# A change to a kernel

A Trainium2 kernel in Tile for eight cores. Each change is traced through the code before it is run; then its result is given, and at the end why.

## The inputs

From the reference program:

~~~python
D_MODEL = 2048
BATCH = 1
SEQ = 128
DEPTH = 1
DEC_BATCH = 1
DEC_SEQ = 512
PAST_LEN = 256
GRID_W = 64
N_HEADS_A = 8
HEAD_K = 128
HEAD_V = 128
WIDTH_A = N_HEADS_A * HEAD_V
N_GROUPS_B = 8
GROUP_C = 128
WIDTH_B = N_GROUPS_B * GROUP_C
MIX_WIDTH = WIDTH_A + WIDTH_B
SGU_CHUNK = 128
DELTA_CHUNK = 64
SHORT_CONV = 5
FFN_CONV = 3
D_FF = 5632
N_MOD = 6
EPS = 1e-6
QK_WIDTH = N_HEADS_A * HEAD_K
QKV_WIDTH = 2 * QK_WIDTH + WIDTH_A
IN_OFFSETS = (QKV_WIDTH, QKV_WIDTH + WIDTH_A, QKV_WIDTH + WIDTH_A + 2 * N_HEADS_A,
              QKV_WIDTH + WIDTH_A + 4 * N_HEADS_A, QKV_WIDTH + WIDTH_A + 4 * N_HEADS_A + WIDTH_B)
P_IN = QKV_WIDTH + WIDTH_A + 4 * N_HEADS_A + 2 * WIDTH_B
kernel_name = "hybrid_gdn_gmlp_flow_step"
_first_inputs = setup_float32
_narrow_inputs = setup_float32
~~~

## The kernel

This version passes the check below. Parts that the changes do not touch are left out, as marked.

~~~python
from collections import deque
import ml_dtypes
import numpy as np
import concourse.bass as bass
from concourse import mybir
F32 = mybir.dt.float32
BF = mybir.dt.bfloat16
A = mybir.AluOpType
AF = mybir.ActivationFunctionType
AX = mybir.AxisListType.X
SP = {mybir.EngineType.SP}
ALLC = ("core_a", "core_b", "hbm")
GROUPS = [list(range(8))]
D = 2048
KT = 16
EPS = 1e-6
FF = 704
LEVELS = (1, 2, 4, 8, 16, 32, 64)
def input_shard_spec():
    return {
        "c": (None, ALLC),
        "c_ctx": (ALLC,),
# ... lines 23 to 37 left out
    ident = (p == f).astype(np.float32)
# ... lines 39 to 60 left out
def kernel(tc, ins, outs):
    nc = tc.nc
    te, ve, se, po, sy = nc.tensor, nc.vector, nc.scalar, nc.gpsimd, nc.sync
    def exchange(out, src, stream=None, **pat):
        with tc.collective(replica_groups=GROUPS, shared_outs=[out], sems=1, stream=stream) as cc:
            (recv,) = cc.sems
            inc = cc.remote_dma_broadcast_einops(out, src, remote_sem=recv, **pat)
            cc.wait_inc(recv, inc, acquire=[out])
    def gather(out, src, pattern="R p f -> S p R f", stream=None):
        exchange(out, src, stream, repeat=pattern)
    def alltoall(out, src, pattern="R p S f -> S p R f", stream=None):
        exchange(out, src, stream, rearrange=pattern)
    pid = nc.partition_id()
# ... lines 74 to 79 left out
    bg = bg_cm.__enter__()
    ps_cm = tc.psum_pool(name="ps", bufs=4)
    psp = ps_cm.__enter__()
    def at(kb, shape, dt, name, bufs=1):
        return bg.tile(shape, dt, name=name, offset=int(kb * 1024), bufs=bufs)
    def bank(tag="f", dt=F32):
        return psp.tile([128, 512 if dt == F32 else 1024], dt, name="ps_" + tag, tag=tag)
    ca = per.tile([128, 256], BF, name="ca")
    sy.dma_start(out=ca[:], in_=ca_d[:, :])
    ident, ones = ca[:, 0:128], ca[:, 128:256]
    stA, stB, stC, stD = (per.tile([128, 128], BF, name="st" + n) for n in "ABCD")
    for st_ in (stB, stA, stD, stC):
        ve.memset(st_[:], 0.0)
    def rows(ap):
        return ap.rearrange("(a p) -> a p", p=128)
    se.dma_start(out=stB[0:2, :], in_=rows(ins["c_ctx"][:]))
    se.dma_start(out=stB[2:4, :], in_=rows(ins["c"][0, :]))
    se.dma_start(out=stA[0:96, :], in_=rows(ins["b_ada"][0, :]))
    se.dma_start(out=stA[96:112, :], in_=rows(ins["norm1_w"][0, :]))
    se.dma_start(out=stA[112:114, :], in_=rows(ins["norm2_w"][0, :]))
    se.dma_start(out=stA[114:116, :], in_=rows(ins["final_norm_w"][:]))
# ... lines 101 to 105 left out
    wab = per.tile([128, KT, 32], BF, name="wab")
    NCB = 256 + 512 + 7 * 128
    cb = per.tile([128, NCB], BF, name="cb")
# ... lines 109 to 111 left out
    adb = per.tile([128, 2, 2], BF, name="adb")
# ... lines 113 to 115 left out
    st0 = per.tile([128, 2, 128], BF, name="st0")
    sguw = per.tile([128, 128], BF, name="sguw")
    sgub = per.tile([1, 128], BF, name="sgub")
    snw = per.tile([128, 128], BF, name="snw")
    xo = per.tile([128, 5, 256], BF, name="xo")
    ada2 = [at(56 + 8 * q, [128, 2, 2048], BF, f"ada2_{q}") for q in range(4)]
    wo = at(100, [128, KT, 256], BF, "wo")
    def load_x(i):
        sy.dma_start(out=xt[i][:], in_=ins["x_prompt"][0] if i == 0 else ins["x_sample"][0, (i - 1) * 128 : i * 128, :])
    def load_w(dst, col):
        sy.dma_start(out=dst, in_=w_in[:, :, bass.ds(col + pid * 128, 128)])
    mhalf = per.tile([128, 1], F32, name="mhalf")
    po.memset(mhalf[:], -0.5)
    epst = per.tile([128, 1], F32, name="epst")
    po.memset(epst[:], EPS)
    def rsqrt(out, src):
        return po.tensor_tensor(out, src, mhalf[0 : out.shape[0], :].to_broadcast([out.shape[0], out.shape[-1]]), op=A.pow)
    def rsqrt_act(out, src, scale):
        return se.activation(out, src, AF.Abs_reciprocal_sqrt, scale=scale, bias=epst[0 : out.shape[0], :])
    with tc.manual_schedule(engines=SP):
# ... lines 136 to 142 left out
    csil = per.tile([128, 2, 2], BF, name="csil")
# ... lines 144 to 146 left out
    colA = per.tile([128, 128], F32, name="colA")
    mods = per.tile([128, 96, 2], F32, name="mods")
    def ada_mm(wtile, lo, n, pm):
        for t in range(n):
            for k in range(2):
                te.matmul(
                    pm[:, (lo + t) * 2 : (lo + t) * 2 + 2],
                    lhsT=wtile[:, k, t * 128 : (t + 1) * 128],
                    rhs=csil[:, k, :],
                    start=k == 0,
                    stop=k == 1,
                )
    def mod_sum(lo, n, rec):
        o = mods[:, lo : lo + n].rearrange("p t v -> p (t v)")
        ve.tensor_reduce(o, rec.rearrange("p r f -> p f r"), axis=AX, op=A.add)
        ve.tensor_tensor(
            mods[:, lo : lo + n],
            mods[:, lo : lo + n],
            colA[:, lo : lo + n].unsqueeze(2).to_broadcast([128, n, 2]),
            op=A.add,
        )
    ssx = per.tile([128, 6], F32, name="ssx")
    rsx = per.tile([128, 6], F32, name="rsx")
    hT = at(0, [128, KT, 640], BF, "hT")
    hflat = hT[:].rearrange("p k t -> p (k t)")
    def ss_act(i, a, b, c):
        se.activation(hflat[:, i * D + a : i * D + b], xt[i][:, a:b], AF.Square, accum_out=ssx[:, c : c + 1])
    def ss_dve(i, a, b, c):
        ve.scalar_tensor_tensor(
            hflat[:, i * D + a : i * D + b], xt[i][:, a:b], 1.0, xt[i][:, a:b], A.mult, A.mult, accum_out=ssx[:, c : c + 1]
        )
    def rstd_x(i):
        ve.tensor_scalar(rsx[:, i : i + 1], ssx[:, i : i + 1], 1.0 / D, EPS, A.mult, A.add)
        rsqrt(rsx[:, i : i + 1], rsx[:, i : i + 1])
    def scale_x(i):
        ve.tensor_scalar(xt[i][:], xt[i][:], rsx[:, i : i + 1], None, A.mult)
    first = per.tile([1, 1], BF, name="first")
    first_f = per.tile([1, 1], F32, name="first_f")
    a1 = per.tile([128, 16, 2], F32, name="a1")
# ... lines 186 to 188 left out
    with tc.manual_schedule(engines={mybir.EngineType.DVE, mybir.EngineType.Activation}):
# ... lines 190 to 214 left out
    with tc.manual_schedule(engines=SP):
        load_w(wq[:, 1], 1024)
        sy.dma_start(out=wab[:], in_=w_in[:, :, 4096:4128])
        sy.dma_start(out=cb[:], in_=cb_d[:, :])
        sy.dma_start(out=adb[:, 0, :], in_=ins["a_log"][0].rearrange("d h -> (d h)").partition_broadcast(128))
        sy.dma_start(out=adb[:, 1, :], in_=ins["dt_bias"][0].rearrange("d h -> (d h)").partition_broadcast(128))
# ... lines 221 to 224 left out
        sy.dma_start(out=stD[15:16, :], in_=ins["gdn_norm_w"][:, :])
# ... lines 226 to 230 left out
        sy.dma_start(out=snw[:], in_=ins["sgu_norm_w"][0].partition_broadcast(128))
        sy.dma_start(out=sguw[:], in_=ins["sgu_w"][0, 0])
        sy.dma_start(out=sgub[:], in_=ins["sgu_b"][0])
        load_w(wt[:, 1], 3072)
        load_w(wu[:], 4128)
        sy.dma_start(out=st0[:, 0, :], in_=ins["state_fwd"][0, 0, 0])
        sy.dma_start(out=st0[:, 1, :], in_=ins["state_bwd"][0, 0, 0])
# ... lines 238 to 240 left out
        sy.dma_start(out=xo[:, 0, :], in_=ins["x_prompt"][0, :, bass.ds(pid * 256, 256)])
# ... lines 242 to 252 left out
        sy.dma_start(out=stC[90:99, h * 64 : h * 64 + 64], in_=fcw[:, bass.ds(base + 640 + pid * FF, 64)])
# ... lines 254 to 272 left out
    CH = (0, 1, 4, 2, 3)
    GR = ((0, 1), (1, 3), (3, 5))
# ... lines 275 to 278 left out
    ZT = []
# ... lines 280 to 290 left out
    XX = at(47.5, [128, 5, 2, 256], BF, "XX")
# ... lines 292 to 294 left out
    def small(name, dt=F32, shape=(128, 5, 2)):
        return per.tile(list(shape), dt, name=name)
    zm = per.tile([128, 7, 2, 128], BF, name="zm")
    wabs = per.tile([128, KT, 4], BF, name="wabs")
    abt = per.tile([128, 5, 4], F32, name="abt")
# ... lines 300 to 305 left out
    E = per.tile([128, 5, 4, 128], BF, name="E")
    colB = per.tile([128, 16], F32, name="colB")
    gnw = per.tile([128, 1], F32, name="gnw")
# ... lines 309 to 317 left out
    ja = per.tile([128, 128], BF, name="ja")
    jk = per.tile([128, 128], BF, name="jk")
    colC = per.tile([128, 110], F32, name="colC")
    i32 = per.tile([128, 32], BF, name="i32")
    m2 = per.tile([128, 128], F32, name="m2")
    mo = per.tile([128, 4, 2, 2], F32, name="mo")
    a2 = per.tile([128, 2, 2], F32, name="a2")
    sg = per.tile([128, 5, 128], BF, name="sg")
    gsv = at(149, [128, 5, 128], BF, "gsv")
    uT = at(150.25, [128, 640], BF, "uT")
    sst = per.tile([128, 5], F32, name="sst")
    rsv = per.tile([128, 5], F32, name="rsv")
    ssr = per.tile([128, 8, 5], F32, name="ssr")
    swT = per.tile([128, 128], BF, name="swT")
    obT = per.tile([128, 640], BF, name="obT")
    svn = at(152.75, [128, 5, 128], BF, "svn")
    idf = per.tile([128, 128], F32, name="idf")
    sso = per.tile([128, 5], F32, name="sso")
    rso = per.tile([128, 5], F32, name="rso")
    oaS = [per.tile([128, n], BF, name=f"oaS{q}") for q, n in enumerate((128, 256, 256))]
    og = per.tile([128, 5, 128], BF, name="og")
    Sb = per.tile([128, 2, 4, 128], BF, name="Sb")
    sto = per.tile([128, 2, 128], BF, name="sto")
    xoT = at(42.25, [128, 2, 640], BF, "xoT")
    nth = [0]
    def scratch():
        nth[0] += 1
        return at(44 + nth[0] % 3, [128, 256], F32, f"th{nth[0]}")
    def silu2(dst, src, n):
        for a in range(0, n, 256):
            b = min(n, a + 256)
            th = scratch()
            se.activation(th[:, 0 : b - a], src[:, a:b], AF.Tanh, scale=0.5)
            ve.scalar_tensor_tensor(dst[:, a:b], th[:, 0 : b - a], 1.0, src[:, a:b], A.add, A.mult)
    fills = deque()
    def fill(n):
        while n > 0 and fills:
            fills.popleft()()
            n -= 1
    def fill_project(w, evac_s, evac_p):
        box = {}
        def sample(k):
            if k == 0:
                box["s"] = bank("f")
            for kk in (k, k + 1):
                te.matmul(
                    box["s"][:], lhsT=w[:, kk, :], rhs=hT[:, kk, 128:640], start=kk == 0, stop=kk == KT - 1
                )
            if k == KT - 2:
                evac_s(box["s"][:])
        def prompt(k):
            if k == 0:
                box["p"] = bank("f")
            for kk in range(k, k + 8):
                te.matmul(
                    box["p"][:, 0:128], lhsT=w[:, kk, :], rhs=hT[:, kk, 0:128], start=kk == 0, stop=kk == KT - 1
                )
            if k == KT - 8:
                evac_p(box["p"][:, 0:128])
# ... lines 377 to 379 left out
    def fill_tokmajor(w, evac):
# ... lines 381 to 394 left out
        return [[lambda i=i, k=k: piece(i, k) for i in c for k in (0, 8)] for c in ((0,), (1, 2, 3, 4))]
    def conv_in(j):
        p_, s_ = fill_project(
            wq[:, j],
            lambda p: se.copy(xpad[:, j, 134:646], p),
            lambda p: ve.tensor_copy(xpad[:, j, 2:130], p),
        )
        fills.extend(p_ + s_)
    def conv5(dst, i, j):
        off = 0 if i == 0 else 132 + (i - 1) * 128
        for s in range(5):
            te.matmul(
                dst, lhsT=xpad[:, j, off + s : off + s + 128], rhs=dconv[:, j * 5 + s, :], start=s == 0, stop=s == 4
            )
    def cols(ap, m, par):
        return ap.rearrange("p (b t m) -> p b t m", t=2, m=m)[:, :, par, :]
    def cols2(ap, m, par):
        return ap.rearrange("p d (b t m) -> p d b t m", t=2, m=m)[:, :, :, par, :]
    def compact(ap, m):
        return ap.rearrange("p d (b m) -> p d b m", m=m)
    def ATt(i, d):
        return E[:, i, 2 * d, :]
    def XT(i, d):
        return XX[:, CH.index(i), d, (1 - d) * 128 : (1 - d) * 128 + 128]
    ET = mybir.EngineType
# ... lines 420 to 481 left out
    def conv_kq(c):
        i = CH[c]
        pc = bank("g")
        conv5(pc[:, 0:128], i, 0)
        conv5(pc[:, 128:256], i, 1)
        silu2(kq[:, i, :], pc, 256)
# ... lines 488 to 509 left out
    def norm_a(g):
        lo, hi = GR[g]
        for c in range(lo, hi):
            i = CH[c]
            se.activation(ja[:], kq[:, i, 0:128], AF.Square, accum_out=ssq[:, c, 0:1])
            ve.scalar_tensor_tensor(
                jk[:], kq[:, i, 128:256], 1.0, kq[:, i, 128:256], A.mult, A.mult, accum_out=ssq[:, c, 1:2]
            )
        rg = rqk[:, lo:hi].rearrange("p c a -> p (c a)")
        ve.tensor_scalar(rg, ssq[:, lo:hi].rearrange("p c a -> p (c a)"), 4.0 * EPS, None, A.add)
        return rsqrt(rg, rg)
    def norm_b(g):
        for c in range(*GR[g]):
            i = CH[c]
            ve.tensor_scalar(kn[:, i, :], kq[:, i, 128:256], rqk[:, c, 1:2], None, A.mult)
            ve.tensor_scalar(qn[:, i, :], kq[:, i, 0:128], rqk[:, c, 0:1], 128.0**-0.5, A.mult, A.mult)
            pT = bank("g", BF)
            te.transpose(pT[:, 0:128], qn[:, i, :], ident)
            te.transpose(pT[:, 128:256], kn[:, i, :], ident)
            se.copy(kqT[:, i, :], pT[:, 0:256])
    def norm_c(g):
        for c in range(*GR[g]):
            i = CH[c]
            pG = bank("g")
            te.matmul(pG[:, 0:256], lhsT=kqT[:, i, 128:256], rhs=kqT[:, i, :], start=True, stop=True)
            Ei = E[:, i].rearrange("p (d f) t -> p d (f t)", f=2)
            ve.tensor_tensor(Ei, pG[:, 0:256].unsqueeze(1).to_broadcast([128, 2, 256]), Ei, op=A.mult)
    conv_in(2)
    def conv_v(cs):
        p = bank("f")
        for n, i in enumerate(cs):
            conv5(p[:, n * 128 : (n + 1) * 128], i, 2)
        silu2(vv[:, cs[0] : cs[-1] + 1].rearrange("p c e -> p (c e)"), p, 128 * len(cs))
    fills.extend([lambda: conv_v((0,)), lambda: conv_v((1, 2)), lambda: conv_v((3, 4))])
    box2 = {}
    def ada_piece(q, h):
        if q == 0 and h == 0:
            box2["pm"] = bank("f")
        for t in range(8 * h, 8 * h + 8):
            for k in range(2):
                o = (q * 16 + t) * 2
                te.matmul(
                    box2["pm"][:, o : o + 2],
                    lhsT=ada2[q][:, k, t * 128 : (t + 1) * 128],
                    rhs=csil[:, k, :],
                    start=k == 0,
                    stop=k == 1,
                )
        if q == 3 and h == 1:
            ve.tensor_copy(m2[:], box2["pm"][:, 0:128])
    fills.extend([lambda q=q, h=h: ada_piece(q, h) for q in range(4) for h in range(2)])
    kdec = at(136, [128, 5, 2, 128], BF, "kdec")
# ... lines 562 to 564 left out
    def kbgs(g):
        for c in range(*GR[g]):
            for d in range(2):
                i = CH[c]
                po.tensor_scalar(kbg[:, i, d, :], kn[:, i, :], beg[:, i, d : d + 1], 0.0, A.mult, A.add)
    wup = {}
    def operands(c):
        i = CH[c]
        for d in range(2):
            po.tensor_scalar(vb[:, i, d, :], vv[:, i, :], beta[:, i, d : d + 1], 0.0, A.mult, A.add)
            po.tensor_scalar(kdec[:, i, d, :], kn[:, i, :], kdx[:, i, d : d + 1], 0.0, A.mult, A.add)
            if i:
                po.tensor_scalar(qdec[:, i, d, :], qn[:, i, :], egc[:, i, d : d + 1], 0.0, A.mult, A.add)
    def modulation():
        box2["mr2"] = at(20, [128, 8, 128], F32, "mr2")
        gather(box2["mr2"][:], m2[:])
        wup_src = ins["w_up"][0].rearrange("(t p) n -> p t n", p=128)
        for j in (3, 0, 1, 2):
            w_ = wup[j] = at(56 + 11 * j, [128, 4, 1408], BF, f"wup{j}")
            for o, c, n in ((0, 0, FF), (768, 5632, 640), (FF, 6272, 64)):
                sy.dma_start(
                    out=w_[:, :, o : o + n], in_=wup_src[:, 4 * j : 4 * j + 4, bass.ds(c + pid * FF, n)]
                )
    def ffn_conv_cols():
        pC_ = bank("g", BF)
        te.transpose(pC_[:, 0:128], stC[:], ident)
        ve.tensor_copy(colC[:], pC_[:, 0:110])
        for q in range(4):
            ve.tensor_copy(i32[32 * q : 32 * q + 32, :], ident[32 * q : 32 * q + 32, 32 * q : 32 * q + 32])
    fills.append(modulation)
    def evac_g(sl, p):
        n = (sl.stop - sl.start) * 128
        silu2(sg[:, sl].rearrange("p c e -> p (c e)"), p, n)
    def evac_sv(sl, p):
        se.activation(gsv[:, sl].rearrange("p c e -> p (c e)"), p, AF.Gelu_apprx_tanh)
        for i in range(sl.start, sl.stop):
            se.activation(ja[:], gsv[:, i, :], AF.Square, accum_out=sst[:, i : i + 1])
    def after_sv():
        gather(ssr[:], sst[:], stream="s")
    for part_ in fill_tokmajor(wt[:, 0], evac_sv):
        fills.extend(part_)
    fills.append(after_sv)
    g_p, g_s = fill_tokmajor(wt[:, 1], evac_g)
    u_p, u_s = fill_project(
        wu,
        lambda p: se.activation(uT[:, 128:640], p, AF.Gelu_apprx_tanh),
        lambda p: se.activation(uT[:, 0:128], p, AF.Gelu_apprx_tanh),
    )
# ... lines 613 to 639 left out
    def merge_b(li, m, g, p1):
# ... lines 641 to 660 left out
        XS = XX[:, lo:hi].rearrange("p c d (s f) -> p (c d) s f", s=2)
# ... lines 662 to 669 left out
    def sgu_a():
        ve.tensor_reduce(rsv[:], ssr[:].rearrange("p r f -> p f r"), axis=AX, op=A.add)
        ve.tensor_scalar(rsv[:], rsv[:], 1.0 / 1024, EPS, A.mult, A.add)
        rsqrt(rsv[:], rsv[:])
        pw_ = bank("f", BF)
        te.transpose(pw_[:, 0:128], sguw[:], ident)
        ve.tensor_copy(swT[:], pw_[:, 0:128])
    def sgu_b(ch):
        pmx = bank("f")
        n = len(ch) * 128
        c0 = ch[0] * 128
        for q, i in enumerate(ch):
            ve.scalar_tensor_tensor(svn[:, i, :], gsv[:, i, :], rsv[:, i : i + 1], snw[:], A.mult, A.mult)
            o = pmx[:, q * 128 : q * 128 + 128]
            te.matmul(o, lhsT=svn[:, i, :], rhs=swT[:], start=True, stop=False)
            te.matmul(o, lhsT=ones[0:1, :], rhs=sgub[:], start=False, stop=True)
        ve.tensor_tensor(obT[:, c0 : c0 + n], pmx[:, 0:n], uT[:, c0 : c0 + n], op=A.mult)
# ... lines 687 to 689 left out
    SETS = ((0, 128, 0), (128, 256, 1), (384, 256, 1))
    def out_mm(chunks, lo):
        po_ = bank("g")
        for c, i in enumerate(chunks):
            o = po_[:, c * 128 : (c + 1) * 128]
            n = 0
            for d in range(2):
                s = i - 1 if d == 0 else 4 - i
                if i > 0:
                    sb = st0[:, d, :] if s == 0 else Sb[:, d, s, :]
                    te.matmul(o, lhsT=qdT[:, i, d, :], rhs=sb, start=n == 0, stop=False)
                    n += 1
                te.matmul(o, lhsT=ATt(i, d), rhs=vn[:, i, d, :], start=n == 0, stop=d == 1)
                n += 1
            se.activation(ja[:], o, AF.Square, accum_out=sso[:, lo + c : lo + c + 1])
        return po_
    def out_gate(po_, chunks, lo):
        for c, i in enumerate(chunks):
            ve.scalar_tensor_tensor(
                og[:, lo + c, :], po_[:, c * 128 : (c + 1) * 128], rso[:, lo + c : lo + c + 1], sg[:, i, :], A.mult, A.mult
            )
    def out_a(chunks, lo):
        po_ = out_mm(chunks, lo)
        hi = lo + len(chunks)
        rsqrt_act(rso[:, lo:hi], sso[:, lo:hi], 1.0 / 128)
        out_gate(po_, chunks, lo)
    def out_b(chunks, lo, dst):
        pto = bank("g", BF)
        for c, i in enumerate(chunks):
            te.transpose(pto[:, c * 128 : (c + 1) * 128], og[:, lo + c, :], ident)
        ve.tensor_scalar(dst, pto[:, 0 : len(chunks) * 128], gnw[:], None, A.mult)
# ... lines 721 to 723 left out
    xm = [per.tile([128, 2, n], BF, name=f"xm{q}") for q, n in enumerate((130, 256, 256))]
    rsB, h2, sqs, wbanks, ssgs = {}, {}, {}, {}, {}
    def ob_part(si):
        N = SETS[si][1]
        for t in range(2):
            pb = wbanks[si, t] = bank("f")
            for r in range(8):
                te.matmul(
                    pb[:, 0:N], lhsT=wo[:, 8 + r, t * 128 : (t + 1) * 128], rhs=obg[si][:, r], start=r == 0, stop=False
                )
    def oa_part(si):
        c0, N, v = SETS[si]
        for t in range(2):
            pb = wbanks[si, t]
            for r in range(8):
                te.matmul(
                    pb[:, 0:N], lhsT=wo[:, r, t * 128 : (t + 1) * 128], rhs=oaG[si][:, r, :], start=False, stop=r == 7
                )
            xc = x1[:, t, c0 : c0 + N]
            ve.scalar_tensor_tensor(xc, pb[:, 0:N], mo[:, 0, t, v : v + 1], xoT[:, t, c0 : c0 + N], A.mult, A.add)
            if t == 0:
                se.mul(xm[si][:, t, 0:N], xc, a2[:, t, v : v + 1])
            else:
                ve.tensor_scalar(xm[si][:, t, 0:N], xc, a2[:, t, v : v + 1], None, A.mult)
        M = N + 2 if si == 0 else N
        h2[si] = at((154, 116.25, 108)[si], [128, 8, 2, M], BF, f"h2_{si}")
        gather(
            h2[si][:].rearrange("p r t f -> p r (t f)"),
            xm[si][:].rearrange("p t f -> p (t f)"),
            stream=("b", "a", "b")[si],
        )
        sqs[si] = at((148.5, 146.5, 147.5)[si], [128, 2, N], BF, f"sq{si}")
        se.activation(sqs[si][:], x1[:, :, c0 : c0 + N], AF.Square)
    def rstd_gather(si):
        nt = SETS[si][1] // 128
        pss = bank("g")
        for c in range(nt):
            for t in range(2):
                te.matmul(
                    pss[:, c : c + 1],
                    lhsT=sqs[si][:, t, c * 128 : (c + 1) * 128],
                    rhs=ones[:, 0:1],
                    start=t == 0,
                    stop=t == 1,
                )
        ssl = per.tile([128, nt], F32, name=f"ssl{si}")
        se.copy(ssl[:], pss[:, 0:nt])
        ssgs[si] = per.tile([128, 8, nt], F32, name=f"ssg{si}")
        gather(ssgs[si][:], ssl[:], stream=("s", "s", None)[si])
    def rstd_bcast(si):
        nt = SETS[si][1] // 128
        rsl = per.tile([128, nt], F32, name=f"rsl{si}")
        ve.tensor_reduce(rsl[:], ssgs[si][:].rearrange("p r f -> p f r"), axis=AX, op=A.add)
        rsqrt_act(rsl[:], rsl[:], 1.0 / D)
        pbc = bank("g")
        for c in range(nt):
            te.matmul(
                pbc[:, c * 128 : (c + 1) * 128],
                lhsT=rsl[:, c : c + 1].to_broadcast([128, 128]),
                rhs=idf[:],
                start=True,
                stop=True,
            )
        rsB[si] = at((34.5, 52.5, 53.5)[si], [128, nt * 128], F32, f"rsB{si}")
        ve.tensor_copy(rsB[si][:], pbc[:, 0 : nt * 128])
    biasC = per.tile([128, 11, 2], F32, name="biasC")
    padsP = at(158.25, [128, 11, 130], BF, "padsP")
    pd = {}
    def pgrid(ct):
        return pd["s"][:, ct, :].rearrange("p (r f) -> p r f", r=10)
    ORDER = (4, 9, 10, 0, 1, 2, 3, 5, 6, 7, 8)
    cnt = [0]
    def wcols(k, ct):
        o = ct * 128 if ct < 5 else 640 if ct == 10 else 768 + (ct - 5) * 128
        return wup[k // 4][:, k % 4, o : o + 128]
    def up(si, ct):
        N = SETS[si][1]
        M = N + 2 if si == 0 else N
        ps_ = bank("f" if ct % 2 else "g")
        for k in range(KT):
            te.matmul(
                ps_[:, 0:M], lhsT=wcols(k, ct), rhs=h2[si][:, k // 2, k % 2, :], start=k == 0, stop=k == KT - 1
            )
        cnt[0] += 1
        if si == 0:
            ve.tensor_copy(biasC[:, ct, :], ps_[:, 128:130])
            ts = at(169.25 + 0.5 * (cnt[0] % 4), [128, 128], F32, f"ts{cnt[0]}")
        else:
            ts = at(100 + cnt[0] % 4, [128, 256], F32, f"ts{cnt[0]}")
        ve.tensor_tensor(ts[:], ps_[:, 0:N], rsB[si][:], op=A.mult)
        if si == 0:
            se.activation(padsP[:, ct, 1:129], ts[:], AF.Identity, bias=biasC[:, ct, 0:1])
        else:
            se.activation(
                pgrid(ct)[:, 4 * si - 3 : 4 * si + 1, 1:65],
                ts[:].rearrange("p (r f) -> p r f", r=4),
                AF.Identity,
                bias=biasC[:, ct, 1:2],
            )
    dgp = at(24, [128, 11, 9, 32], BF, "dgp")
    pfills = deque()
    def pfill(n):
        while n > 0 and pfills:
            pfills.popleft()()
            n -= 1
    def diag(ct):
        if ct < 10:
            w_ = colC[:, 0:90].rearrange("p (h t c) -> p h t c", h=2, c=5)[:, ct // 5, :, ct % 5]
        else:
            w_ = colC[:, 90:99]
        po.tensor_tensor(
            dgp[:, ct],
            i32[:].unsqueeze(1).to_broadcast([128, 9, 32]),
            w_.unsqueeze(2).to_broadcast([128, 9, 32]),
            op=A.mult,
        )
    pfills.extend([lambda ct=ct: diag(ct) for ct in range(11)])
    def bcol(blocks, name):
        b = per.tile([128, 4], F32, name=name)
        def row(i):
            for cg, ct in blocks[i]:
                po.tensor_copy(
                    b[32 * cg : 32 * cg + 32, i : i + 1], colC[32 * i : 32 * i + 32, 99 + ct : 100 + ct]
                )
        pfills.extend([lambda i=i: row(i) for i in range(4)])
        return b
    TAIL = (
# ... lines 851 to 855 left out
    GATE = tuple(tuple((j, j) for j in range(4)) for _ in range(4))
    VAL = tuple(tuple((j, 5 + j) for j in range(4)) for _ in range(4))
# ... lines 858 to 860 left out
    held = deque()
    def slot(g, li, n=0):
        p1 = merge_a(li, LEVELS[li], g)
        flush()
        held.append((li, LEVELS[li], g, p1))
        fill(n)
    def flush():
        while held:
            merge_b(*held.popleft())
# ... lines 870 to 891 left out
    decays(3)
    fill(1)
    flush()
    kbgs(2)
    decays(4)
    norm_c(2)
    slot(0, 2, 2)
    for n, (g, li) in enumerate(
        ((1, 0), (2, 0), (0, 3), (1, 1), (2, 1), (0, 4), (1, 2), (2, 2), (0, 5), (1, 3), (2, 3), (0, 6), (1, 4))
    ):
        slot(g, li, 2 if n < 3 else 3)
        if 3 <= n <= 7:
            operands(n - 3)
        if n == 10:
            mod_sum(32, 64, box2["mr2"][:])
            ve.tensor_copy(mo[:], mods[:, 32:96].rearrange("p (m t) v -> p m t v", m=4)[:, :, bass.ds(pid * 2, 2), :])
            ve.scalar_tensor_tensor(
                a2[:], mo[:, 2], 1.0, colA[:, 112:114].unsqueeze(2).to_broadcast([128, 2, 2]), A.add, A.mult
            )
            ve.tensor_copy(xm[0][:, :, 128:130], mo[:, 1])
    for d in range(2):
        pv = bank("g")
# ... lines 914 to 916 left out
        else:
            se.copy(vn[:, 0, d, :], pv[:, 0:128])
    fill(max(0, len(fills) - n_late))
    slot(2, 4)
    pP = out_mm((0,), 0)
    ve.tensor_scalar(rso[:, 0:1], sso[:, 0:1], 1.0 / 128, EPS, A.mult, A.add)
    rsqrt(rso[:, 0:1], rso[:, 0:1])
    sgu_a()
    slot(1, 5, 2)
    out_gate(pP, (0,), 0)
    out_b((0,), 0, oaS[0][:])
    oaG[0] = at(162, [128, 8, 128], BF, "oaG0")
    gather(oaG[0][:], oaS[0][:], stream="a")
    sgu_b((0,))
    obg[0] = at(164.25, [128, 8, 128], BF, "obg0")
    gather(obg[0][:], obT[:, 0:128], stream="s")
    slot(2, 5, 2)
    for i in CH[1:]:
        pQ = bank("g", BF)
        for d in range(2):
            te.transpose(pQ[:, d * 128 : d * 128 + 128], qdec[:, i, d, :], ident)
        se.copy(qdT[:, i].rearrange("p d t -> p (d t)"), pQ[:, 0:256])
    slot(1, 6, 2)
    slot(2, 6, 2)
    flush()
    fill(99)
    pfill(11)
    sgu_b((1, 2, 3, 4))
    for t in range(2):
        px = bank("f", BF)
        for i in range(5):
            te.transpose(px[:, i * 128 : (i + 1) * 128], xo[:, i, t * 128 : (t + 1) * 128], ident)
        ve.tensor_copy(xoT[:, t, :], px[:, 0:640])
    for i in CH[1:]:
        pw = bank("g")
        for d in range(2):
            te.matmul(pw[:, d * 128 : d * 128 + 128], lhsT=kbg[:, i, d, :], rhs=XT(i, d), start=True, stop=True)
        se.mul(nwT[:, i].rearrange("p d t -> p (d t)"), pw[:, 0:256], -1.0)
    obgs = at(108, [128, 8, 512], BF, "obgs")
    obg[1], obg[2] = obgs[:, :, 0:256], obgs[:, :, 256:512]
    gather(obgs[:], obT[:, 128:640])
    ve.tensor_copy(idf[:], ident)
    for s in range(4):
        pvs = []
        for d in range(2):
            i = 1 + s if d == 0 else 4 - s
            sb = st0[:, d, :] if s == 0 else Sb[:, d, s, :]
            pv = bank("g")
            pvs.append(pv)
            te.matmul(pv[:, 0:128], lhsT=XT(i, d), rhs=vb[:, i, d, :], start=True, stop=False)
            te.matmul(pv[:, 0:128], lhsT=nwT[:, i, d, :], rhs=sb, start=False, stop=True)
            if d == 0:
                ve.tensor_copy(vn[:, i, d, :], pv[:, 0:128])
            else:
                se.copy(vn[:, i, d, :], pv[:, 0:128])
        if s < 3:
            for d in range(2):
                i = 1 + s if d == 0 else 4 - s
                te.matmul(pvs[d][:, 128:256], lhsT=kdec[:, i, d, :], rhs=vn[:, i, d, :], start=True, stop=True)
            for f32 in range(2):
                for d in range(2):
                    i = 1 + s if d == 0 else 4 - s
                    sf = st0[:, d, :] if s == 0 else Sf[:, d, :]
                    o = Sf[:, d, :] if f32 else Sb[:, d, s + 1, :]
                    ve.scalar_tensor_tensor(o, sf, egl[:, i, d : d + 1], pvs[d][:, 128:256], A.mult, A.add)
        if s == 1:
            ob_part(0)
            oa_part(0)
            rstd_gather(0)
    rsqrt_act(first_f[:], epst[0:1, :], 1.0)
    out_a((1, 2), 1)
    out_b((1, 2), 1, oaS[1][:])
    oaG[1] = at(124.25, [128, 8, 256], BF, "oaG1")
    gather(oaG[1][:], oaS[1][:], stream="a")
    out_a((3, 4), 3)
    out_b((3, 4), 3, oaS[2][:])
    oaG[2] = at(30.5, [128, 8, 256], BF, "oaG2")
    gather(oaG[2][:], oaS[2][:], stream="b")
    pvs = []
    for d in range(2):
# ... lines 997 to 1000 left out
    po.memset(pads[:, :, 0:66], 0.0)
    po.memset(pads[:, :, 594:660], 0.0)
    po.memset(pads[:, :, 65:659].rearrange("p c (r f) -> p c r f", f=66)[:, :, :, 0:2], 0.0)
    rstd_bcast(0)
    pfill(99)
    for ct in ORDER[:3]:
        up(0, ct)
    ob_part(1)
    oa_part(1)
    for ct in ORDER[3:5]:
        up(0, ct)
    rstd_gather(1)
    ob_part(2)
    oa_part(2)
    for ct in ORDER[5:8]:
        up(0, ct)
    rstd_gather(2)
    for ct in ORDER[8:]:
        up(0, ct)
    ordered.__exit__(None, None, None)
    str_ = at(149, [128, 8, 256], BF, "str")
    gather(str_[:], sto[:].rearrange("p d e -> p (d e)"), stream="s")
    for d in range(2):
        sy.dma_start(out=outs[2 + d][0, 0].rearrange("h k e -> k h e"), in_=str_[:, :, d * 128 : d * 128 + 128])
    wdn = at(0, [128, 6, D], BF, "wdn")
    wd = ins["w_down"][0]
    for n, b in enumerate((0, 1, 2, 4)):
        sy.dma_start(out=wdn[32 * n : 32 * n + 32, 4, :], in_=wd[512 + 32 * b : 544 + 32 * b, :])
    for n, b in enumerate((3, 5)):
        sy.dma_start(out=wdn[32 * n : 32 * n + 32, 5, :], in_=wd[512 + 32 * b : 544 + 32 * b, :])
    for i in range(4):
        for j in range(4):
            sy.dma_start(
                out=wdn[32 * j : 32 * j + 32, i, :], in_=wd[128 * j + 32 * i : 128 * j + 32 * i + 32, :]
            )
    CS = ((0, 128), (128, 192), (320, 320))
    actT = at(45, [128, 6, 640], BF, "actT")
    def conv(blocks, si):
        pcs = [bank("f") for _ in range(4)]
        order = [(i, cg, ct) for i in range(4) for cg, ct in blocks[i]]
        r0, nr = ((1, 0), (0, 3), (3, 5))[si]
        for tap in range(9) if si else range(3, 6):
            dy, dx = tap // 3, tap % 3
            for i, cg, ct in order:
                r = slice(32 * i, 32 * i + 32)
                te.matmul(
                    pcs[i][32 * cg : 32 * cg + 32, 0 : CS[si][1]],
                    lhsT=dgp[r, ct, tap, :],
                    rhs=pgrid(ct)[r, r0 + dy : r0 + dy + nr, dx : dx + 64] if si else padsP[r, ct, dx : dx + 128],
                    start=tap == (0 if si else 3),
                    stop=tap == (8 if si else 5),
                    tile_position=(32 * i, 32 * cg),
                    skip_group_check=True,
                )
        return pcs
    gts = {}
    def conv_tail(si):
        c0, N = CS[si]
        pcs = conv(TAIL, si)
        base = (165.25, 116.25, 119.25)[si]
        u_ = N / 512
        gtl = at(base + 4 * u_, [128, 2, N], BF, f"gtl{si}")
        gt5 = [at(base + (6 + q) * u_, [128, N], BF, f"gt5{si}_{q}") for q in range(2)]
        c = slice(c0, c0 + N)
        for i in range(4):
            src = pcs[i][:, 0:N]
            if i < 2:
                se.activation(gtl[64:96, i, :], src[0:32], AF.Silu, bias=bT[0:32, i : i + 1])
                se.activation(gt5[i][96:128, :], src[32:64], AF.Silu, bias=bT[32:64, i : i + 1])
            else:
                se.activation(gt5[i - 2][64:96, :], src[0:32], AF.Silu, bias=bT[0:32, i : i + 1])
        for i in range(4):
            src = pcs[i][:, 0:N]
            if i < 2:
                ve.scalar_tensor_tensor(
                    actT[32 * i : 32 * i + 32, 4, c], src[64:96], bT[64:96, i : i + 1], gtl[64:96, i, :], A.add, A.mult
                )
            else:
                o = actT[64:128, 4, c] if i == 2 else actT[0:64, 5, c]
                ve.scalar_tensor_tensor(
                    o, src[64:128], bT[64:128, i : i + 1], gt5[i - 2][64:128, :], A.add, A.mult
                )
    def conv_gate(si):
        c0, N = CS[si]
        gts[si] = at((165.25, 116.25, 119.25)[si], [128, 4, N], BF, f"gts{si}")
        pcs = conv(GATE, si)
        for i in range(4):
            se.activation(gts[si][:, i, :], pcs[i][:, 0:N], AF.Silu, bias=bG[:, i : i + 1])
    def conv_val(si):
        c0, N = CS[si]
        pcs = conv(VAL, si)
        for i in range(4):
            ve.scalar_tensor_tensor(
                actT[:, i, c0 : c0 + N], pcs[i][:, 0:N], bV[:, i : i + 1], gts[si][:, i, :], A.add, A.mult
            )
    KORD = (4, 5, 0, 1, 2, 3)
    DOWN = (
        (0, 128, ((0, 128),)),
        (128, 192, ((0, 96), (96, 96))),
        (320, 192, ((0, 96), (96, 96))),
        (512, 128, ((0, 128),)),
    )
    def down(g, tags="fg"):
        c0, N, _ = DOWN[g]
        part = at((161.25, 124.5, 62, 74)[g], [128, 16, N], BF, f"part{g}")
        for t in range(16):
            ps_ = bank(tags[t % 2])
            for n, k in enumerate(KORD):
                kk = 64 if k == 5 else 128
                te.matmul(
                    ps_[:, 0:N],
                    lhsT=wdn[0:kk, k, t * 128 : (t + 1) * 128],
                    rhs=actT[0:kk, k, c0 : c0 + N],
                    start=n == 0,
                    stop=n == 5,
                )
            if t % 2:
                se.copy(part[:, t, :], ps_[:, 0:N])
            else:
                ve.tensor_copy(part[:, t, :], ps_[:, 0:N])
        rec = at((165.25, 56, 68, 78)[g], [128, 8, 2 * N], BF, f"rec{g}")
        alltoall(rec[:], part[:].rearrange("p (s t) f -> p s (t f)", s=8))
        return rec
    def finish_tokens(g, rec):
        c0, N, tiles = DOWN[g]
        v = 1 if c0 else 0
        x2 = at((132, 133, 134.5, 136)[g], [128, 2, N], F32, f"x2_{g}")
        sq2 = at((137, 137.5, 138.25, 139)[g], [128, 2, N], BF, f"sq2_{g}")
        xf = at((139.5, 140, 140.75, 141.5)[g], [128, 2, N], BF, f"xf_{g}")
        for t in range(2):
            pr = bank("fg"[t])
            for r in range(8):
                te.matmul(
                    pr[:, 0:N], lhsT=ident, rhs=rec[:, r, t * N : t * N + N], start=r == 0, stop=r == 7
                )
            ve.scalar_tensor_tensor(
                x2[:, t, :], pr[:, 0:N], mo[:, 3, t, v : v + 1], x1[:, t, c0 : c0 + N], A.mult, A.add
            )
            se.mul(xf[:, t, :], x2[:, t, :], colA[:, 114 + t : 115 + t])
            se.activation(sq2[:, t, :], x2[:, t, :], AF.Square)
        nt = len(tiles)
        ysd = at((142, 142.75, 144, 145.25)[g], [128, nt, 258], BF, f"ysd{g}")
        if nt > 1:
            ve.memset(ysd[96:128], 0.0)
        pz = bank("g")
        for q, (o, n) in enumerate(tiles):
            py = bank("f", BF)
            for t in range(2):
                te.transpose(py[0:n, t * 128 : t * 128 + 128], xf[:, t, o : o + n], ident)
            for t in range(2):
                te.matmul(
                    pz[0:n, q : q + 1], lhsT=sq2[:, t, o : o + n], rhs=ones[:, 0:1], start=t == 0, stop=t == 1
                )
            se.copy(ysd[0:n, q, 0:256], py[0:n, 0:256])
            ve.tensor_copy(ysd[0:n, q, 256:257], pz[0:n, q : q + 1])
            ve.tensor_tensor(ysd[0:n, q, 257:258], pz[0:n, q : q + 1], ysd[0:n, q, 256:257], op=A.subtract)
        yr = at((108, 82, 90.5, 112.5)[g], [128, 8, nt * 258], BF, f"yr{g}")
        gather(yr[:], ysd[:].rearrange("p q f -> p (q f)"))
        yv = yr[:].rearrange("p r (q f) -> p r q f", q=nt)
        rsy = per.tile([128, nt], F32, name=f"rsy{g}")
        for q, (o, n) in enumerate(tiles):
            ve.tensor_reduce(rsy[:, q : q + 1], yv[:, :, q, 256:258], axis=mybir.AxisListType.XY, op=A.add)
        rsqrt_act(rsy[:], rsy[:], 1.0 / D)
        for q, (o, n) in enumerate(tiles):
            yo = at(24 + 4 * ((g * 2 + q) % 3), [128, 8, 256], BF, f"yo{g}_{q}")
            ve.tensor_scalar(yo[0:n, 0:5], yv[0:n, 0:5, q, 0:256], rsy[0:n, q : q + 1], None, A.mult)
            se.mul(yo[0:n, 5:8], yv[0:n, 5:8, q, 0:256], rsy[0:n, q : q + 1])
            dst = outs[1][0, c0 + o - 128 : c0 + o - 128 + n, :] if c0 else outs[0][0]
            sy.dma_start(out=dst, in_=yo[0:n].rearrange("p r f -> p (r f)"))
    rstd_bcast(1)
    for n, ct in enumerate(ORDER):
        up(1, ct)
        if n == 2:
            conv_tail(0)
        if n == 4:
            conv_gate(0)
        if n == 6:
            conv_val(0)
    rstd_bcast(2)
    for n, ct in enumerate(ORDER):
        up(2, ct)
        if n == 1:
            conv_tail(1)
        if n == 3:
            conv_gate(1)
        if n == 5:
            conv_val(1)
        if n == 7:
            conv_tail(2)
        if n == 9:
            conv_gate(2)
    recs = [down(0, "gg")]
    conv_val(2)
    recs.append(down(1, "gg"))
    finish_tokens(0, recs[0])
    recs.append(down(2))
    finish_tokens(1, recs[1])
    recs.append(down(3))
    finish_tokens(2, recs[2])
    finish_tokens(3, recs[3])
    ps_cm.__exit__(None, None, None)
    bg_cm.__exit__(None, None, None)
    per_cm.__exit__(None, None, None)
~~~

## The check

Each version is built for the chip and then run in the instruction-level simulator with its race detector on. The run must end, and the outputs must be finite and agree with the reference within bounds. A version can fail by a data race, a semaphore race, a deadlock, NaN or inf, wrong values, a read of memory that it has not written, or a refusal by the build. The simulator fills memory that was never written with NaN and refuses most reads of bytes that still belong to an earlier tile. Tile gives a tile its slot at its first write; tiles of one tag take their slots in the order in which the code first writes them, while other ready work may be reordered; a deadlock over slots is found when the kernel is built.

## Change 1, to the kernel above

~~~diff
--- before.py
+++ after.py
@@ -534,13 +534,11 @@
             te.matmul(pG[:, 0:256], lhsT=kqT[:, i, 128:256], rhs=kqT[:, i, :], start=True, stop=True)
             Ei = E[:, i].rearrange("p (d f) t -> p d (f t)", f=2)
             ve.tensor_tensor(Ei, pG[:, 0:256].unsqueeze(1).to_broadcast([128, 2, 256]), Ei, op=A.mult)
-    conv_in(2)
     def conv_v(cs):
         p = bank("f")
         for n, i in enumerate(cs):
             conv5(p[:, n * 128 : (n + 1) * 128], i, 2)
         silu2(vv[:, cs[0] : cs[-1] + 1].rearrange("p c e -> p (c e)"), p, 128 * len(cs))
-    fills.extend([lambda: conv_v((0,)), lambda: conv_v((1, 2)), lambda: conv_v((3, 4))])
     box2 = {}
     def ada_piece(q, h):
         if q == 0 and h == 0:
@@ -592,6 +590,8 @@
         for q in range(4):
             ve.tensor_copy(i32[32 * q : 32 * q + 32, :], ident[32 * q : 32 * q + 32, 32 * q : 32 * q + 32])
     fills.append(modulation)
+    conv_in(2)
+    fills.extend([lambda: conv_v((0,)), lambda: conv_v((1, 2)), lambda: conv_v((3, 4))])
     def evac_g(sl, p):
         n = (sl.stop - sl.start) * 128
         silu2(sg[:, sl].rearrange("p c e -> p (c e)"), p, n)
@@ -810,7 +810,7 @@
             ts = at(169.25 + 0.5 * (cnt[0] % 4), [128, 128], F32, f"ts{cnt[0]}")
         else:
             ts = at(100 + cnt[0] % 4, [128, 256], F32, f"ts{cnt[0]}")
-        ve.tensor_tensor(ts[:], ps_[:, 0:N], rsB[si][:], op=A.mult)
+        ins_ = ve.tensor_tensor(ts[:], ps_[:, 0:N], rsB[si][:], op=A.mult)
         if si == 0:
             se.activation(padsP[:, ct, 1:129], ts[:], AF.Identity, bias=biasC[:, ct, 0:1])
         else:
@@ -820,6 +820,7 @@
                 AF.Identity,
                 bias=biasC[:, ct, 1:2],
             )
+        return ins_.ins
     dgp = at(24, [128, 11, 9, 32], BF, "dgp")
     pfills = deque()
     def pfill(n):
@@ -903,8 +904,19 @@
         if 3 <= n <= 7:
             operands(n - 3)
         if n == 10:
-            mod_sum(32, 64, box2["mr2"][:])
-            ve.tensor_copy(mo[:], mods[:, 32:96].rearrange("p (m t) v -> p m t v", m=4)[:, :, bass.ds(pid * 2, 2), :])
+            own = bass.ds(pid * 2, 2)
+            ve.tensor_reduce(
+                mo[:].rearrange("p m t v -> p m (t v)"),
+                box2["mr2"][:].rearrange("p r (m f) -> p m f r", m=4)[:, :, bass.ds(pid * 4, 4), :],
+                axis=AX,
+                op=A.add,
+            )
+            ve.tensor_tensor(
+                mo[:],
+                mo[:],
+                colA[:, 32:96].rearrange("p (m t) -> p m t", m=4)[:, :, own].unsqueeze(3).to_broadcast([128, 4, 2, 2]),
+                op=A.add,
+            )
             ve.scalar_tensor_tensor(
                 a2[:], mo[:, 2], 1.0, colA[:, 112:114].unsqueeze(2).to_broadcast([128, 2, 2]), A.add, A.mult
             )
@@ -938,24 +950,25 @@
         se.copy(qdT[:, i].rearrange("p d t -> p (d t)"), pQ[:, 0:256])
     slot(1, 6, 2)
     slot(2, 6, 2)
+    fill(max(0, len(fills) - 6))
     flush()
-    fill(99)
-    pfill(11)
-    sgu_b((1, 2, 3, 4))
     for t in range(2):
         px = bank("f", BF)
         for i in range(5):
             te.transpose(px[:, i * 128 : (i + 1) * 128], xo[:, i, t * 128 : (t + 1) * 128], ident)
         ve.tensor_copy(xoT[:, t, :], px[:, 0:640])
+    ve.tensor_copy(idf[:], ident)
     for i in CH[1:]:
         pw = bank("g")
         for d in range(2):
             te.matmul(pw[:, d * 128 : d * 128 + 128], lhsT=kbg[:, i, d, :], rhs=XT(i, d), start=True, stop=True)
         se.mul(nwT[:, i].rearrange("p d t -> p (d t)"), pw[:, 0:256], -1.0)
+    ob_part(0)
+    oa_part(0)
+    rstd_gather(0)
+    pfill(11)
     obgs = at(108, [128, 8, 512], BF, "obgs")
     obg[1], obg[2] = obgs[:, :, 0:256], obgs[:, :, 256:512]
-    gather(obgs[:], obT[:, 128:640])
-    ve.tensor_copy(idf[:], ident)
     for s in range(4):
         pvs = []
         for d in range(2):
@@ -969,6 +982,7 @@
                 ve.tensor_copy(vn[:, i, d, :], pv[:, 0:128])
             else:
                 se.copy(vn[:, i, d, :], pv[:, 0:128])
+        fill(2)
         if s < 3:
             for d in range(2):
                 i = 1 + s if d == 0 else 4 - s
@@ -979,16 +993,22 @@
                     sf = st0[:, d, :] if s == 0 else Sf[:, d, :]
                     o = Sf[:, d, :] if f32 else Sb[:, d, s + 1, :]
                     ve.scalar_tensor_tensor(o, sf, egl[:, i, d : d + 1], pvs[d][:, 128:256], A.mult, A.add)
-        if s == 1:
-            ob_part(0)
-            oa_part(0)
-            rstd_gather(0)
-    rsqrt_act(first_f[:], epst[0:1, :], 1.0)
-    out_a((1, 2), 1)
+        fill(1)
+        if s == 2:
+            sgu_b((1, 2, 3, 4))
+            gather(obgs[:], obT[:, 128:640])
+            rsqrt_act(first_f[:], epst[0:1, :], 1.0)
+    rstd_bcast(0)
+    p1_ = out_mm((1, 2), 1)
+    rsqrt_act(rso[:, 1:3], sso[:, 1:3], 1.0 / 128)
+    p2_ = out_mm((3, 4), 3)
+    rsqrt_act(rso[:, 3:5], sso[:, 3:5], 1.0 / 128)
+    out_gate(p1_, (1, 2), 1)
+    up(0, ORDER[0])
     out_b((1, 2), 1, oaS[1][:])
     oaG[1] = at(124.25, [128, 8, 256], BF, "oaG1")
     gather(oaG[1][:], oaS[1][:], stream="a")
-    out_a((3, 4), 3)
+    out_gate(p2_, (3, 4), 3)
     out_b((3, 4), 3, oaS[2][:])
     oaG[2] = at(30.5, [128, 8, 256], BF, "oaG2")
     gather(oaG[2][:], oaS[2][:], stream="b")
@@ -1001,20 +1021,19 @@
     po.memset(pads[:, :, 0:66], 0.0)
     po.memset(pads[:, :, 594:660], 0.0)
     po.memset(pads[:, :, 65:659].rearrange("p c (r f) -> p c r f", f=66)[:, :, :, 0:2], 0.0)
-    rstd_bcast(0)
-    pfill(99)
-    for ct in ORDER[:3]:
+    pfill(4)
+    for ct in ORDER[1:5]:
         up(0, ct)
     ob_part(1)
     oa_part(1)
-    for ct in ORDER[3:5]:
-        up(0, ct)
+    up(0, ORDER[5])
     rstd_gather(1)
+    up(0, ORDER[6])
     ob_part(2)
     oa_part(2)
-    for ct in ORDER[5:8]:
-        up(0, ct)
+    up(0, ORDER[7])
     rstd_gather(2)
+    pfill(99)
     for ct in ORDER[8:]:
         up(0, ct)
     ordered.__exit__(None, None, None)
@@ -1024,15 +1043,22 @@
         sy.dma_start(out=outs[2 + d][0, 0].rearrange("h k e -> k h e"), in_=str_[:, :, d * 128 : d * 128 + 128])
     wdn = at(0, [128, 6, D], BF, "wdn")
     wd = ins["w_down"][0]
-    for n, b in enumerate((0, 1, 2, 4)):
-        sy.dma_start(out=wdn[32 * n : 32 * n + 32, 4, :], in_=wd[512 + 32 * b : 544 + 32 * b, :])
-    for n, b in enumerate((3, 5)):
-        sy.dma_start(out=wdn[32 * n : 32 * n + 32, 5, :], in_=wd[512 + 32 * b : 544 + 32 * b, :])
-    for i in range(4):
-        for j in range(4):
-            sy.dma_start(
-                out=wdn[32 * j : 32 * j + 32, i, :], in_=wd[128 * j + 32 * i : 128 * j + 32 * i + 32, :]
-            )
+    def load_wdn(after):
+        def load(k, p, n, row):
+            x = sy.dma_start(out=wdn[p : p + n, k, :], in_=wd[row : row + n, :])
+            tc.add_manual_dep(
+                x.ins,
+                after.name,
+                mybir.DependencyInfo(mybir.DependencyClass.Sync, mybir.DependencyReason.DATA),
+                reason="behind the exchanges",
+            )
+        for n, b in enumerate((0, 1, 2, 4)):
+            load(4, 32 * n, 32, 512 + 32 * b)
+        for n, b in enumerate((3, 5)):
+            load(5, 32 * n, 32, 512 + 32 * b)
+        for i in range(4):
+            for j in range(4):
+                load(i, 32 * j, 32, 128 * j + 32 * i)
     CS = ((0, 128), (128, 192), (320, 320))
     actT = at(45, [128, 6, 640], BF, "actT")
     def conv(blocks, si):
@@ -1097,13 +1123,16 @@
     DOWN = (
         (0, 128, ((0, 128),)),
         (128, 192, ((0, 96), (96, 96))),
-        (320, 192, ((0, 96), (96, 96))),
-        (512, 128, ((0, 128),)),
+        (320, 256, ((0, 128), (128, 128))),
+        (576, 64, ((0, 64),)),
     )
-    def down(g, tags="fg"):
+    parts, recs = {}, {}
+    def down(g, t0, t1, tags="fg"):
         c0, N, _ = DOWN[g]
-        part = at((161.25, 124.5, 62, 74)[g], [128, 16, N], BF, f"part{g}")
-        for t in range(16):
+        if t0 == 0:
+            parts[g] = at((161.25, 124.5, 62, 74)[g], [128, 16, N], BF, f"part{g}")
+        part = parts[g]
+        for t in range(t0, t1):
             ps_ = bank(tags[t % 2])
             for n, k in enumerate(KORD):
                 kk = 64 if k == 5 else 128
@@ -1118,15 +1147,21 @@
                 se.copy(part[:, t, :], ps_[:, 0:N])
             else:
                 ve.tensor_copy(part[:, t, :], ps_[:, 0:N])
-        rec = at((165.25, 56, 68, 78)[g], [128, 8, 2 * N], BF, f"rec{g}")
-        alltoall(rec[:], part[:].rearrange("p (s t) f -> p s (t f)", s=8))
-        return rec
-    def finish_tokens(g, rec):
+        if t1 == 16:
+            rec = recs[g] = at((165.25, 56, 70, 80)[g], [128, 8, 2 * N], BF, f"rec{g}")
+            alltoall(rec[:], part[:].rearrange("p (s t) f -> p s (t f)", s=8))
+    yrs = {}
+    def finish_a(g):
         c0, N, tiles = DOWN[g]
+        rec = recs[g]
         v = 1 if c0 else 0
-        x2 = at((132, 133, 134.5, 136)[g], [128, 2, N], F32, f"x2_{g}")
-        sq2 = at((137, 137.5, 138.25, 139)[g], [128, 2, N], BF, f"sq2_{g}")
-        xf = at((139.5, 140, 140.75, 141.5)[g], [128, 2, N], BF, f"xf_{g}")
+        x2 = at((132, 133, 134.5, 136.5)[g], [128, 2, N], F32, f"x2_{g}")
+        sq2 = at((137.5, 138, 138.75, 139.75)[g], [128, 2, N], BF, f"sq2_{g}")
+        xf = at((140, 140.5, 141.25, 142.25)[g], [128, 2, N], BF, f"xf_{g}")
+        nt = len(tiles)
+        ysd = at((142.5, 143.25, 144.5, 145.75)[g], [128, nt, 258], BF, f"ysd{g}")
+        if nt > 1:
+            ve.memset(ysd[64:128], 0.0)
         for t in range(2):
             pr = bank("fg"[t])
             for r in range(8):
@@ -1136,13 +1171,10 @@
             ve.scalar_tensor_tensor(
                 x2[:, t, :], pr[:, 0:N], mo[:, 3, t, v : v + 1], x1[:, t, c0 : c0 + N], A.mult, A.add
             )
-            se.mul(xf[:, t, :], x2[:, t, :], colA[:, 114 + t : 115 + t])
+            ve.tensor_scalar(xf[:, t, :], x2[:, t, :], colA[:, 114 + t : 115 + t], None, A.mult)
             se.activation(sq2[:, t, :], x2[:, t, :], AF.Square)
-        nt = len(tiles)
-        ysd = at((142, 142.75, 144, 145.25)[g], [128, nt, 258], BF, f"ysd{g}")
-        if nt > 1:
-            ve.memset(ysd[96:128], 0.0)
         pz = bank("g")
+        pys = []
         for q, (o, n) in enumerate(tiles):
             py = bank("f", BF)
             for t in range(2):
@@ -1154,22 +1186,27 @@
             se.copy(ysd[0:n, q, 0:256], py[0:n, 0:256])
             ve.tensor_copy(ysd[0:n, q, 256:257], pz[0:n, q : q + 1])
             ve.tensor_tensor(ysd[0:n, q, 257:258], pz[0:n, q : q + 1], ysd[0:n, q, 256:257], op=A.subtract)
-        yr = at((108, 82, 90.5, 112.5)[g], [128, 8, nt * 258], BF, f"yr{g}")
+        yr = yrs[g] = at((108, 84, 92.25, 112.5)[g], [128, 8, nt * 258], BF, f"yr{g}")
         gather(yr[:], ysd[:].rearrange("p q f -> p (q f)"))
-        yv = yr[:].rearrange("p r (q f) -> p r q f", q=nt)
+    def finish_b(g):
+        c0, N, tiles = DOWN[g]
+        nt = len(tiles)
+        yv = yrs[g][:].rearrange("p r (q f) -> p r q f", q=nt)
         rsy = per.tile([128, nt], F32, name=f"rsy{g}")
         for q, (o, n) in enumerate(tiles):
             ve.tensor_reduce(rsy[:, q : q + 1], yv[:, :, q, 256:258], axis=mybir.AxisListType.XY, op=A.add)
         rsqrt_act(rsy[:], rsy[:], 1.0 / D)
         for q, (o, n) in enumerate(tiles):
-            yo = at(24 + 4 * ((g * 2 + q) % 3), [128, 8, 256], BF, f"yo{g}_{q}")
+            yo = at((24, 28, 32, 24, 28, 0)[g * 2 + q - (g > 0)], [128, 8, 256], BF, f"yo{g}_{q}")
             ve.tensor_scalar(yo[0:n, 0:5], yv[0:n, 0:5, q, 0:256], rsy[0:n, q : q + 1], None, A.mult)
             se.mul(yo[0:n, 5:8], yv[0:n, 5:8, q, 0:256], rsy[0:n, q : q + 1])
             dst = outs[1][0, c0 + o - 128 : c0 + o - 128 + n, :] if c0 else outs[0][0]
             sy.dma_start(out=dst, in_=yo[0:n].rearrange("p r f -> p (r f)"))
     rstd_bcast(1)
     for n, ct in enumerate(ORDER):
-        up(1, ct)
+        x_ = up(1, ct)
+        if n == 0:
+            load_wdn(x_)
         if n == 2:
             conv_tail(0)
         if n == 4:
@@ -1187,17 +1224,26 @@
             conv_val(1)
         if n == 7:
             conv_tail(2)
-        if n == 9:
-            conv_gate(2)
-    recs = [down(0, "gg")]
+    conv_gate(2)
+    down(0, 0, 16, "gg")
     conv_val(2)
-    recs.append(down(1, "gg"))
-    finish_tokens(0, recs[0])
-    recs.append(down(2))
-    finish_tokens(1, recs[1])
-    recs.append(down(3))
-    finish_tokens(2, recs[2])
-    finish_tokens(3, recs[3])
+    tail = tc.manual_schedule(engines={ET.PE, ET.DVE, ET.Activation, ET.Pool})
+    tail.__enter__()
+    down(1, 0, 16)
+    down(2, 0, 4)
+    finish_a(0)
+    down(2, 4, 10)
+    finish_a(1)
+    down(2, 10, 16)
+    down(3, 0, 6)
+    finish_b(0)
+    finish_b(1)
+    down(3, 6, 16)
+    finish_a(2)
+    finish_a(3)
+    finish_b(2)
+    finish_b(3)
+    tail.__exit__(None, None, None)
     ps_cm.__exit__(None, None, None)
     bg_cm.__exit__(None, None, None)
     per_cm.__exit__(None, None, None)
~~~

### Trace

1. Inventory, in diff order.
 - Fills: `conv_in(2)` and the three `conv_v` thunks are queued after `modulation` (PSUM tag "f", `xpad`, `vv`).
 - `up` returns its DVE instruction.
 - n==10: `mo` is reduced straight from `mr2`, sliced by `pid`.
 - Before the scan: `fill(len-6)`; `idf`, `ob_part(0)`, `oa_part(0)` and `rstd_gather(0)` move up; `pfill` moves.
 - In the scan: `fill(2)` and `fill(1)`; `sgu_b` and the `obgs` gather move to s==2.
 - After the scan: `rstd_bcast(0)`, two `out_mm`, and `up(0, ORDER[0])` come early.
 - `wdn` loads are held behind `up(1, ORDER[0])`.
 - `DOWN` goes from 128,192,192,128 to 128,192,256,64; `down` is split by t; the offsets of `rec`, `x2`, `sq2`, `xf`, `ysd`, `yr`, `yo` change.
 - `finish_tokens` is split; the tail becomes a manual schedule over PE, DVE, Activation and Pool.

2. Is `vv` written before `operands(n - 3)` reads it? The sample part of `conv_in` has 8 pieces (k=0,2,..,14) and the prompt part 2; `ada_piece` has 8 and `modulation` 1. So `conv_v((0,))` is now pop 20 of that group, where it was pop 11. The printed pops up to n=3 are 1+2+2+2+2+3 = 12. The remaining pops lie in left-out lines around `decays`, so this cannot be decided from the print.

3. Is the new `mo` the same number? `m2` column is `(q*16+t)*2+v`. The view `p r (m f) -> p m f r` with m=4 has f = 2t+v, so `bass.ds(pid * 4, 4)` picks t = 2·pid and 2·pid+1, both v. The output is [128,4,4] and the input [128,4,4,8], reduced over r=8. `colA[:, 32:96]` with `own` picks the same t, broadcast over v. All operands are in SBUF with at most three free dims. Columns 32:96 of `mods` had only the old `mo` copy as printed reader. Values agree.

4. Do the six late fills finish in time? s=0 pops 2+1 and s=1 pops 2+1, so all six are done before `sgu_b((1, 2, 3, 4))` at s==2 reads `uT`. One side effect: `xoT` spans 42.25 to 44.75 KiB (2·640·2 = 2560 bytes), while `scratch` uses 44 to 47. `xoT` is now written before the last six fills. If one of these runs `silu2`, its scratch at 44 would wait on `xoT`. The queue order of `g_s` and `u_s` is left out, so this stays open.

5. `ob_part(0)` and `oa_part(0)` early: they read `obg[0]` and `oaG[0]`, both gathered before `slot(2, 5, 2)`, and `xoT`, written just above. `idf` is now copied before `rstd_bcast(0)` uses it. `p1_`, `p2_`, the `up` bank and `pto` are at most four "g" banks, and `pbc` is released by its copy to `rsB`. What earlier held 34.5 KiB, where `rsB0` now lands sooner, is not printed.

6. `load_wdn`: the dependency points from each load to `up(1, 4)`'s DVE multiply, traced just before. Loads precede `down(0, 0, 16, "gg")`, their first reader. No cycle shows, since that multiply does not read `wdn`.

7. Tail buffers, added in bytes per partition.
 - `part1`: 124.5, 16·192·2 = 6144, to 130.5.
 - `rec1`: 56, 8·384·2 = 6144, to 62.
 - `part2`: 62, 16·256·2 = 8192, to 70.
 - `rec2`: 70, 8·512·2 = 8192, to 78.
 - `part3`: offset tuple `(161.25, 124.5, 62, 74)[g]` unchanged, so 74, 16·64·2 = 2048, to 76.
 - `rec3`: 80 to 82.

 Before the change `part2` was 6144 bytes (62 to 68), `rec2` was 68 to 74, and `part3` began at 74 exactly. Now `part3` (74–76) lies wholly inside `rec2` (70–78).

8. Are the two alive together? `down(2, 10, 16)` ends with `t1 == 16`, so `rec2` is made and `alltoall` fills it. Next come `down(3, 0, 6)`, then `finish_b(0)`, `finish_b(1)` and `down(3, 6, 16)`. Only then does `finish_a(2)` run `te.matmul(... rhs=rec[:, r, t * N : t * N + N] ...)`, the last reader of `rec2`. Every write of `part3` therefore stands between the fill of `rec2` and its reads.

9. Following the order: `part3`'s first write is `ve.tensor_copy(part[:, 0, :], ps_[:, 0:64])`. It needs the bytes of `rec2` freed, which needs `finish_a(2)`'s matmuls. The tail's PE order is manual, so those follow the matmuls of `down(3, 6, 16)`. `down(3)` makes 16 banks, 8 of tag "f" and 8 of "g", with 4 buffers each. t=0..7 can fill all eight; t=8 needs the "f" bank of t=0 released by that same `tensor_copy`. So the copy waits on `rec2`'s release, the release waits on PE passing t=8, and t=8 waits on the copy: a cycle. In DVE's manual order, `finish_b(0)` and `finish_a(2)`'s DVE work follow the blocked copy.

10. Could `part3` take the bytes first and `rec2` wait? Then `rec2`'s exchange would need `part3` released, which comes after `alltoall` of g=3, traced later on the same default stream. That again puts a later exchange ahead of an earlier one. The Pool queue is in the manual set, and the Trainium skill's tensor-engine page gives the vector, scalar and GpSimd queues as strict FIFO, so no reshuffle at run time would undo it. How a collective is placed on engines is not printed, so this branch is less firm than step 9, which follows the written order.

11. Remaining places. `ysd`: `if nt > 1: ve.memset(ysd[64:128], 0.0)`. For g=3, tiles are `((0, 64),)`, nt=1, so no memset runs; writes cover `ysd[0:64]` only, while `gather(yr[:], ysd[:]...)` reads all 128 partitions. That is a read of unwritten bytes in partitions 64–127, a second fault met only when the kernel runs. For g=1, rows 96–127 are covered by the memset; for g=2 all 128 are written. `yo` for the last tile sits at 0, over `wdn`, whose readers precede it.

12. Weighing: two faults stand in the print. The unwritten rows of `ysd3` would be a G, but only in simulation. The overlap of `part3` with the live `rec2` makes a cycle through slots, PSUM banks and the manual PE order, and a slot cycle is met while the kernel is built. The forecast is that the version fails first by deadlock.

Verdict before the run: it deadlocks (chance of passing: 3 in 100).

### Result

The version deadlocked.

~~~text
concourse.bass_interp.DeadlockException: Deadlock detected!
Tile ps_f_4466 (needed by I-4467, InstMatmult from kernel.py::1139) is waiting for a slot of tag 'f' of pool 'ps' (bufs=4); all of that tag's slots are held by ps_f_4383, ps_f_4399, ps_f_4415, ps_f_4450.
Tile part3_4382 (needed by I-4398, InstTensorCopy from kernel.py::1147) is waiting for a slot of tag 'offset=75776 bytes=2048 bufs=1 align_bytes=32' of pool 'bg' (bufs=1); live tiles on the bytes of that tag's free slots: rec2_4377.
If the tiles on a line above must be live at the same time, raise bufs= for their tag or give some of them another tag.
If tiles on the same bytes must be live at the same time, give one of them other bytes, for example with offset= or a larger ring window.
Core 0, ins I-4406, InstTensorCopy from kernel.py::1149 deadlocked waiting for instruction I-4390, InstTensorCopy from kernel.py::1149 to start in instruction I-4406
Core 0, ins I-4414, InstTensorCopy from kernel.py::1147 deadlocked waiting for instruction I-4398, InstTensorCopy from kernel.py::1147 to start in instruction I-4414
Core 0, ins I-4422, InstTensorCopy from kernel.py::1149 deadlocked waiting for instruction I-4406, InstTensorCopy from kernel.py::1149 to start in instruction I-4422
Core 0, ins I-4430, InstTensorCopy from kernel.py::1147 deadlocked waiting for instruction I-4414, InstTensorCopy from kernel.py::1147 to start in instruction I-4430
Core 0, ins I-4432, InstTensorReduce from kernel.py::1197 deadlocked waiting for instruction I-4422, InstTensorCopy from kernel.py::1149 to start in instruction I-4432
Core 0, ins I-4433, InstActivation from kernel.py::134 deadlocked waiting for instruction I-4432, InstTensorReduce from kernel.py::1197 to complete in instruction I-4433
Core 0, ins I-4433, InstActivation from kernel.py::134 deadlocked waiting for instruction I-4430, InstTensorCopy from kernel.py::1147 to start in instruction I-4433
[cut]
~~~

## Why change 1 failed

Another version passed the same check. Against the failing version:

~~~diff
--- before.py
+++ after.py
@@ -901,8 +901,8 @@
         ((1, 0), (2, 0), (0, 3), (1, 1), (2, 1), (0, 4), (1, 2), (2, 2), (0, 5), (1, 3), (2, 3), (0, 6), (1, 4))
     ):
         slot(g, li, 2 if n < 3 else 3)
-        if 3 <= n <= 7:
-            operands(n - 3)
+        if 5 <= n <= 9:
+            operands(n - 5)
         if n == 10:
             own = bass.ds(pid * 2, 2)
             ve.tensor_reduce(
@@ -1130,7 +1130,7 @@
     def down(g, t0, t1, tags="fg"):
         c0, N, _ = DOWN[g]
         if t0 == 0:
-            parts[g] = at((161.25, 124.5, 62, 74)[g], [128, 16, N], BF, f"part{g}")
+            parts[g] = at((161.25, 124.5, 62, 78)[g], [128, 16, N], BF, f"part{g}")
         part = parts[g]
         for t in range(t0, t1):
             ps_ = bank(tags[t % 2])
@@ -1160,7 +1160,7 @@
         xf = at((140, 140.5, 141.25, 142.25)[g], [128, 2, N], BF, f"xf_{g}")
         nt = len(tiles)
         ysd = at((142.5, 143.25, 144.5, 145.75)[g], [128, nt, 258], BF, f"ysd{g}")
-        if nt > 1:
+        if tiles[0][1] < 128:
             ve.memset(ysd[64:128], 0.0)
         for t in range(2):
             pr = bank("fg"[t])
~~~

The cause is arithmetic on offsets. `(320, 256, ((0, 128), (128, 128)))` enlarges `rec2` to 8·512·2 = 8192 bytes at 70 KiB, so it ends at 78 KiB. `part3` still starts at 74 KiB: 75776 is 74·1024, and 16·64·2 = 2048 bytes. In the original kernel the same offset 74 was safe, because `rec2` was 6144 bytes at 68 and ended exactly there.

`rec2` is live from the exchange that ends `down(2, 10, 16)` until the matmuls of `finish_a(2)`. `down(3, 0, 6)` and `down(3, 6, 16)` are traced in between, so the copies into `part3` wait for `rec2`. The PE order is manual, and each uncopied bank stays held. The four "f" banks are `ps_f_4383`, `ps_f_4399`, `ps_f_4415` and `ps_f_4450`, by the id spacing t = 0, 2, 4 and 6. `ps_f_4466`, t = 8, has no slot, and PE never reaches `finish_a(2)`. The lines I-4406 to I-4433 are copies and `finish_b(0)` work queued behind.

The deciding rule is in the message: a tile on bytes of a live tile waits for its release.

Moving `part3` to 78 places it at 78 to 80, between `rec2` and `rec3` (80). That is a cure, not a silenced check.

On a chip. The build stops while the instructions are being ordered, so no program exists and nothing reaches a chip.

The trace in hindsight. The forecast was right. Step 9 decided it, with the overlap from step 7: the message names `part3`, `rec2` and a fifth "f" bank, whose id spacing puts it at t = 8, as the step said. The instruction listed as needing `part3`, I-4398, is by its spacing the t = 1 copy rather than t = 0; both write `part3`.



Step 10's branch did not arise: `rec2` took the bytes first, so the reasoning there was not tested. Step 4's `xoT` doubt did not stop the build, since only two waiting tiles are listed. The earlier holder of 34.5 KiB in step 5 did not stop it either, since `rsB0` is not among the waiting tiles. Step 2 rested on left-out pops and stays open: the passing version calls `operands` two slots later, which fits that doubt, but the failing version was never simulated, so nothing shown proves that the move was needed. Step 11's unwritten `ysd3` rows were not run; the passing version lacks that fault, because `if tiles[0][1] < 128:` now clears rows 64 to 127.

To carry over. When a token split changes tile sizes and some offsets of an offset table, recompute every neighbour's end in bytes. For two tiles that overlap, check whether the later one's writes come, in the manual order, before the earlier one's last reader, and count the PSUM banks held meanwhile.
